# A change to a kernel

A Trainium2 kernel in Tile. Each change is traced through the code before it is run; then its result is given, and at the end why.

## The inputs

From the reference program:

~~~python
D_MODEL = 1024
BATCH = 1
SEQ = 256
DEPTH = 1
DEC_BATCH = 1
DEC_SEQ = 2048
PAST_LEN = 512
GRID_W = 64
N_HEADS = 4
HEAD_DIM = 64
V_DIM = 2 * HEAD_DIM
ATTN_WIDTH = N_HEADS * V_DIM
QK_WIDTH = N_HEADS * 2 * HEAD_DIM
N_FOUR_GROUPS = 4
FOUR_GROUP = 128
FOUR_WIDTH = N_FOUR_GROUPS * FOUR_GROUP
PROJ_WIDTH = 2 * QK_WIDTH + ATTN_WIDTH + FOUR_WIDTH
MIX_WIDTH = ATTN_WIDTH + FOUR_WIDTH
D_FF = 4 * D_MODEL
ROPE_BASE = 10000.0
ROPE_AXIS_DIM = HEAD_DIM // 2
Q_BLOCK = 128
EPS = 1e-6
kernel_name = "hybrid_diffattn_fnet_prefix_dit_step"
_drawn_inputs = setup_inputs
def setup_inputs(seed: int = 0) -> dict:
    key = jax.random.key(seed)
    ks = jax.random.split(key, 24)
    f32 = jnp.float32
    nrm = lambda k, shape, s: (jax.random.normal(k, shape, f32) * s)
    return {
        'x_prompt': nrm(ks[0], (BATCH, SEQ, D_MODEL), 1.0),
        'x_sample': nrm(ks[1], (DEC_BATCH, DEC_SEQ, D_MODEL), 1.0),
        'c': nrm(ks[2], (DEC_BATCH, D_MODEL), 1.0),
        'cache_k': nrm(ks[3], (DEC_BATCH, DEPTH, PAST_LEN, N_HEADS, 2, HEAD_DIM), 1.0),
        'cache_v': nrm(ks[4], (DEC_BATCH, DEPTH, PAST_LEN, N_HEADS, V_DIM), 1.0),
        'c_ctx': nrm(ks[5], (D_MODEL,), 1.0),
        'w_mod': nrm(ks[6], (DEPTH, D_MODEL, 6 * D_MODEL), 0.5 * D_MODEL ** -0.5),
        'b_mod': nrm(ks[7], (DEPTH, 6 * D_MODEL), 0.02),
        'norm1_g': 1.0 + nrm(ks[8], (DEPTH, D_MODEL), 0.02),
        'w_in': nrm(ks[9], (DEPTH, D_MODEL, PROJ_WIDTH), D_MODEL ** -0.5),
        'q_norm_g': 1.0 + nrm(ks[10], (DEPTH, HEAD_DIM), 0.02),
        'k_norm_g': 1.0 + nrm(ks[11], (DEPTH, HEAD_DIM), 0.02),
        'lambda_q1': nrm(ks[12], (DEPTH, HEAD_DIM), 0.1),
        'lambda_k1': nrm(ks[13], (DEPTH, HEAD_DIM), 0.1),
        'lambda_q2': nrm(ks[14], (DEPTH, HEAD_DIM), 0.1),
        'lambda_k2': nrm(ks[15], (DEPTH, HEAD_DIM), 0.1),
        'subln_g': 1.0 + nrm(ks[16], (DEPTH, V_DIM), 0.02),
        'w_four': nrm(ks[17], (DEPTH, N_FOUR_GROUPS, FOUR_GROUP, FOUR_GROUP), FOUR_GROUP ** -0.5),
        'w_out': nrm(ks[18], (DEPTH, MIX_WIDTH, D_MODEL), MIX_WIDTH ** -0.5),
        'norm2_g': 1.0 + nrm(ks[19], (DEPTH, D_MODEL), 0.02),
        'w1': nrm(ks[20], (DEPTH, D_MODEL, D_FF), D_MODEL ** -0.5),
        'w2': nrm(ks[21], (DEPTH, D_FF, D_MODEL), D_FF ** -0.5),
    }
def setup_inputs(seed=0):
    import zlib
    import numpy as np
    out = dict(_drawn_inputs(seed))
    spreads = {}
    factors = {'cache_k': 4.783,
     'cache_v': 4.024,
     'norm1_g': 3.117,
     'q_norm_g': 8.0,
     'k_norm_g': 2.759,
     'lambda_q1': 8.0,
     'lambda_k1': 3.667,
     'lambda_q2': 64.0,
     'lambda_k2': 8.0,
     'subln_g': 23.943,
     'norm2_g': 6.17}
    for name, (base, spread) in spreads.items():
        noise = np.random.default_rng([zlib.crc32(name.encode()), seed]).standard_normal(out[name].shape)
        drawn = base * np.exp(spread * noise) if base else spread * noise
        out[name] = __import__('jax').numpy.asarray(drawn.astype(out[name].dtype))
    for name, factor in factors.items():
        out[name] = (out[name] * factor).astype(out[name].dtype)
    return out
~~~

## The kernel

This version passes the check below. Parts that the changes do not touch are left out, as marked.

~~~python
import math
from contextlib import ExitStack
import numpy as np
import concourse.bass as bass
import concourse.tile as tile
from concourse import mybir
from concourse.masks import make_identity
F32 = mybir.dt.float32
F32R = mybir.dt.float32r
AF = mybir.ActivationFunctionType
ALU = mybir.AluOpType
AX = mybir.AxisListType
PSUM = bass.MemoryType.PSUM
DRAM = bass.MemoryType.DRAM
P = 128
D = 1024
KD = D // P
# ... lines 18 to 22 left out
DFF = 4096
# ... lines 24 to 26 left out
TSTEP, AVS = 5.2, 6
FULL = (4, 14)
PSCALE = 512 / math.sqrt(256 * 128)
def f32(ap):
    return ap.bitcast(F32)
def body(tc, a, out):
    nc = tc.nc
    ctx = ExitStack()
    with ctx:
# ... lines 36 to 55 left out
        ident = cst("ident", [P, P])
# ... lines 57 to 61 left out
        modc = cst("modc", [P, 48, 2])
        scale1 = cst("scale1", [P, KD, 2])
        scale2 = cst("scale2", [P, KD, 2])
# ... lines 65 to 146 left out
        def mk_gate(pps, dst, c0, s, halves=(0, 1)):
            for hf in halves:
                pg = pps.tile([P, 512], F32, tag="pg", name=f"pg{c0}_{s}_{hf}", bufs=1)
                for j in range(4):
                    col = modc[:, c0 + hf * 4 + j, s:s + 1]
                    nc.tensor.matmul(pg[:, j * P:(j + 1) * P], col.to_broadcast([P, P]), ident, start=True, stop=True)
                nc.scalar.copy(dst[:, hf * 512:hf * 512 + 512], pg)
        def norm(pool, xt, nm, dst=None):
            junk = pool.tile([P, D], mybir.dt.bfloat16, tag="nsq", name=f"nsq{nm}", bufs=1)
# ... lines 156 to 158 left out
            rs = pool.tile([P, 1], F32, tag="nrs", name=f"nrs{nm}")
            pow_mhalf(rs, ss, 1)
            nc.vector.tensor_scalar_mul(xt if dst is None else dst, xt, rs)
        def mod_T(pool, pps, xn, scale, shift0, s, nm, bufs=1):
            hT = pool.tile([P, KD, P], F32, tag="hT", name=f"hT{nm}", bufs=bufs)
            for b in range(2):
                pt = pps.tile([P, 4, P], F32, tag="pt", name=f"pt{nm}_{b}")
# ... lines 166 to 168 left out
                for j in range(4):
                    k = b * 4 + j
                    nc.scalar.activation(hT[:, k, :], pt[:, j, :], AF.Identity,
                                         bias=modc[:, shift0 + k, s:s + 1], scale=scale[:, k, s:s + 1])
            return hT
        right = ExitStack()
        with ExitStack() as c1:
            p1 = c1.enter_context(tc.tile_pool(name="p1", bufs=2))
            wp = c1.enter_context(tc.tile_pool(name="p1w", bufs=1))
            pp = c1.enter_context(tc.tile_pool(name="p1p", bufs=2, space=PSUM))
            pps = c1.enter_context(tc.tile_pool(name="p0p", bufs=1, space=PSUM))
# ... lines 180 to 182 left out
            def t2r(nm):
                return po.tile([P, 512], F32R, tag="t2r", name=nm, bufs=6)
            X, HH, PJ, RS, QK = {}, {}, {}, {}, {}
# ... lines 186 to 203 left out
            def squares(i, m, single=False):
                if m == 0:
                    RS[i] = (p1.tile([P, 16], F32, tag="qss", name=f"qss{i}"), p1.tile([P, 16], F32, tag="qrs", name=f"qrs{i}"))
                ss, rs = RS[i]
                sq = t2(f"sq{i}_{m}")
                nc.scalar.activation(sq, PJ[i, m], AF.Square)
                nc.vector.tensor_reduce(ss[:, m * 8:m * 8 + 8], sq.rearrange("p (g d) -> p g d", d=64), axis=AX.X, op=ALU.add)
                c = slice(m * 8, m * 8 + 8) if single else slice(0, 16)
                if m == 1 or single:
                    nc.vector.tensor_scalar(ss[:, c], ss[:, c], 1.0 / 64, EPS, op0=ALU.mult, op1=ALU.add)
                    nc.gpsimd.tensor_tensor(rs[:, c], ss[:, c], mhalf[:, c], op=ALU.pow)
# ... lines 215 to 219 left out
            def qk_post(i, ms=(0, 1), dst=None):
# ... lines 221 to 224 left out
                rs = RS[i][1]
# ... lines 226 to 254 left out
            def head_T(src, nm):
                pt = pp.tile([P, 4, P], F32, tag="pt", name=f"pt{nm}")
# ... lines 257 to 259 left out
                ptf = pt.rearrange("p h t -> p (h t)")
# ... lines 261 to 344 left out
            with tc.manual_schedule():
                with tc.tile_pool(name="p0r", bufs=3) as rows, tc.tile_pool(name="p0m", bufs=KD - 3, side="right") as more:
# ... lines 347 to 356 left out
                    pt0 = [pp.tile([P, 4, P], F32, tag="pt", name=f"pta0_{b}") for b in range(2)]
# ... lines 358 to 375 left out
                with tc.tile_pool(name="p0h", bufs=6, reuse_waits="tile") as halves:
# ... lines 377 to 414 left out
                    pt1 = [pp.tile([P, 4, P], F32, tag="pt", name=f"pta1_{b}") for b in range(2)]
# ... lines 416 to 438 left out
                po = c1.enter_context(tc.tile_pool(name="p1o", bufs=2, reuse_waits="tile"))
# ... lines 440 to 449 left out
            wm, LAST = None, N1 - 1
# ... lines 451 to 557 left out
        with ExitStack() as c2:
            yp = c2.enter_context(tc.tile_pool(name="f_y", bufs=1, side="right", reuse_waits="tile"))
            ft = c2.enter_context(tc.tile_pool(name="f_t", bufs=2, reuse_waits="tile"))
            fw = c2.enter_context(tc.tile_pool(name="f_w", bufs=1, reuse_waits="tile"))
            pp = c2.enter_context(tc.tile_pool(name="f_p", bufs=2, space=PSUM, reuse_waits="tile"))
# ... lines 563 to 573 left out
            def pab(nm):
                return pp.tile([P, 512], F32, tag="ab", name=f"pab{nm}", bufs=5)
# ... lines 576 to 617 left out
            def even_odd(n, t):
                d, T = DD[n], n // P // 2
# ... lines 620 to 633 left out
            def prep(n):
                for _ in range(min(n, len(PREP))):
                    fn, *args = PREP.pop(0)
                    fn(*args)
            def head_T2(m, pt):
                for h in range(H):
                    nc.tensor.transpose(pt[:, h * P:h * P + P], qko[m][:, h * P:h * P + P], ident)
                return [f32(x).rearrange("p (h t) -> p h t", h=H) for x in split(pt, f"qkT{LAST}_{m}")]
            with tc.manual_schedule():
                ptq = [pp.tile([P, 512], F32, tag="y", name=f"pt{LAST}_{m}", bufs=3) for m in range(2)]
# ... lines 644 to 646 left out
                jm, k0, kn = (fw.tile([P, P], F32, tag=x, name=x) for x in ("jm", "k0", "kn"))
                for t in (jm, k0, kn):
                    nc.gpsimd.memset(t, 0.0)
                nc.gpsimd.tensor_copy(jm[:, 1:P], ident[:, P - 1:0:-1])
                nc.gpsimd.tensor_copy(k0[:, 0:1], ident[:, 0:1])
                nc.gpsimd.tensor_scalar(kn[:, 0:1], ident[:, 0:1], -1.0, 0.0, op0=ALU.mult, op1=ALU.add)
# ... lines 653 to 667 left out
                A = [None] * 4
# ... lines 669 to 682 left out
                for nm in ("c256", "s256", "c1024", "s1024", "c512", "s512"):
                    MT[nm] = [dft(m, nm, t) for t, m in enumerate(mats[nm])]
# ... lines 685 to 690 left out
                for g in range(4):
                    B = ab(g, 1, [O[t] for t in range(4)], so, 512, "o")
# ... lines 693 to 702 left out
                for n, (ea, ma, eb, mb), w, p in (
# ... lines 704 to 707 left out
                    for g in range(4):
# ... lines 709 to 714 left out
                        if n == "e" and g == 0:
                            q_store(LAST, parts[1])
# ... lines 717 to 722 left out
        with ExitStack() as c3_:
            aks = [kv_even.enter_context(tc.tile_pool(name="a_ke", bufs=1, side="right", reuse_waits="tile")),
                   c3_.enter_context(tc.tile_pool(name="a_ko", bufs=1, side="right", reuse_waits="tile"))]
# ... lines 726 to 728 left out
            pS = c3_.enter_context(tc.tile_pool(name="a_ps", bufs=1, space=PSUM, reuse_waits="tile"))
# ... lines 730 to 756 left out
            class Group:
                def __init__(self, hd, g):
                    self.hd, self.g, self.nm = hd, g, f"{hd.nm}_{g}"
                    self.S, self.mx, self.sm, self.p0, self.p1, self.tot = {}, {}, {}, {}, {}, {}
                    self.pt, self.A = {}, {}
                    self.po = None
# ... lines 763 to 770 left out
                def bank(self, nm, tag):
                    if self.edge is not None:
                        self.edge += 1
                        tag = "pt" if self.edge % 7 > 4 else "S"
# ... lines 775 to 777 left out
                def fill(self, j, m, b):
# ... lines 779 to 784 left out
                    S = self.bank(f"S{self.nm}_{j}_{m}_{b}", "S")
# ... lines 786 to 793 left out
                def exp(self, j, m, b):
# ... lines 795 to 807 left out
                    nc.scalar.activation(dst, S, AF.Exp, bias=self.mx[j][:, m, 6:7], accum_out=self.sm[j][:, m, b:b + 1])
# ... lines 809 to 830 left out
                def tr(self, kb):
                    if not kb:
                        self.edge = -1 if self.last else None
                    pt = self.bank(f"pt{self.nm}_{kb}", "pt")
                    for t in range(2):
                        for j in range(2):
                            c = (t * 2 + j) * P
                            nc.tensor.transpose(pt[:, c:c + P], self.p0[j][:, (kb + t) * P:(kb + t + 1) * P], ident)
                    self.pt[kb] = pt
                def ah(self, kb):
                    full = kb in self.hd.vf
                    t = at.tile([P, 512], F32 if full else F32R, tag="af" if full else "ah", name=f"ah{self.nm}_{kb}", bufs=2 if full else 4)
                    nc.scalar.copy(t, self.pt[kb])
                    self.A[kb] = [t]
                def al(self, kb):
                    t = at.tile([P, 512], F32R, tag="al", name=f"al{self.nm}_{kb}", bufs=4)
                    nc.vector.tensor_sub(t, self.pt[kb], f32(self.A[kb][0]))
                    self.A[kb].append(t)
                def mul(self, kb):
                    if self.po is None:
                        self.po = pS.tile([P, 512], F32, tag="po", name=f"po{self.nm}")
                    A = self.A.pop(kb)
                    for t in range(2):
# ... lines 854 to 857 left out
                        if len(A) == 1:
                            nc.tensor.matmul(self.po[:, 0:256], self.hd.vf[kb][:, t, :], A[0][:, c], start=first, stop=last)
                        else:
                            mm3(self.po[:, 0:256], self.hd.V[:, kb + t, 0, :], self.hd.V[:, kb + t, 1, :], A[0][:, c], A[1][:, c], first, last)
                def o1(self):
                    self.oT = at.tile([P, 256], F32, tag="oT", name=f"oT{self.nm}")
                    nc.scalar.copy(self.oT, self.po[:, 0:256])
                def o2(self):
                    for j in range(2):
                        nc.tensor.transpose(self.po[:, 256 + j * P:256 + j * P + P], self.oT[:, j * P:j * P + P], ident)
                def o3(self):
                    self.o = at.tile([P, 256], F32, tag="o", name=f"o{self.nm}")
                    nc.vector.tensor_copy(self.o, self.po[:, 256:512])
                def o4(self):
                    osq = at.tile([P, P], F32, tag="osq", name=f"osq{self.nm}", bufs=1)
                    self.oss = at.tile([P, 4], F32, tag="oss", name=f"oss{self.nm}")
                    for j in range(2):
                        nc.scalar.activation(osq, self.o[:, j * P:j * P + P], AF.Square, accum_out=self.oss[:, j:j + 1])
# ... lines 876 to 883 left out
            class Prompt(Group):
# ... lines 885 to 887 left out
                def scores(self, j):
                    self.S[j] = self.bank(f"S{self.nm}_{j}", "pt")
# ... lines 890 to 896 left out
                def exp(self, j):
# ... lines 898 to 900 left out
                    for m, d in enumerate((self.p0[j], self.p1[j])):
                        nc.scalar.activation(d, S[:, m * 256:m * 256 + 256], AF.Exp, bias=self.tl[j][:, m:m + 1],
                                             accum_out=self.tl[j][:, 2 + m:3 + m])
# ... lines 904 to 910 left out
                def ah(self):
                    t = at.tile([P, 512], F32R, tag="ahp", name=f"ah{self.nm}", bufs=1)
                    nc.scalar.copy(t, self.pt[0])
                    self.A[0] = [t]
                def al(self):
                    t = at.tile([P, 512], F32R, tag="alp", name=f"al{self.nm}", bufs=1)
                    nc.vector.tensor_sub(t, self.pt[0], f32(self.A[0][0]))
                    self.A[0].append(t)
                def mul(self):
                    self.po = self.bank(f"po{self.nm}", "pt")
                    super().mul(0)
                def o2(self):
                    self.po = self.bank(f"oo{self.nm}", "pt")
                    super().o2()
            ev = []
            def add(t, fn, *args):
                ev.append((t, len(ev), fn, args))
            T = TSTEP
            u = T / 5.0
            def load_wout():
# ... lines 931 to 934 left out
                for n, k in ((0, 0), (0, 1), (1, 2), (1, 3), (2, 4), (2, 5), (2, 6), (2, 7)):
                    w = f32(ts[n])[:, k % 2 * D:k % 2 * D + D] if n < 2 else f32(ts[n])[:, (k - 4) * D:(k - 3) * D]
                    nc.sync.dma_start(w, wv[:, k, :])
                    WOUT.append(w)
            for h in range(H):
                hd, hp = Head(0, h), Head(1, h)
                base = h * 32 * T
                add(base - 18 * T + 0.7 if h else -3.04 * T, hd.load_k)
                add(base - 14 * T + 0.7 if h else 0.9 * T, hd.load_v)
                add(base - 13 * T + 0.7 if h else 0.91 * T, hp.load_k)
                add(base - 13 * T + 0.71 if h else 0.92 * T, hp.load_v)
                gp, r = Prompt(hp, 0), base + 10 * T
                add(r - 2 * T, gp.qload)
                for j in range(2):
                    for t, fn in ((5.25, gp.scores), (5.85, gp.rowmax), (6.33, gp.exp), (8.0, gp.combine)):
                        add(r + t * u, fn, j)
                    r += 2 * T
                for t, fn, *args in ((5.25, gp.tr, 0), (6.33, gp.ah), (6.95, gp.al), (15.25, gp.mul), (16.33, gp.o1),
                                     (25.25, gp.o2), (25.9, gp.o3), (27.32, gp.o4), (28.557, gp.o5), (29.0, gp.o6)):
                    add(r + t * u, fn, *args)
                for g in range(hd.ng):
                    gr = Group(hd, g)
                    add(base - 2 * T + 0.6 * u if base else -3.03 * T, gr.qload)
                    for st in range(4):
                        j, m = divmod(st, 2)
                        t0 = base + st * T
                        for b in range(hd.nbk):
                            add(t0 - T + (0.76 + 0.66 * b) * u, gr.fill, j, m, b)
                            add(t0 - T + (1.26 + 0.66 * b) * u, gr.rowmax, j, m, b)
# ... lines 964 to 968 left out
                    for q in range(4):
                        w = base + (AVS + q) * T
# ... lines 971 to 976 left out
                        for n, kb in enumerate(order):
# ... lines 978 to 981 left out
                            add(w + T + (3.9 + 0.01 * n) * u, gr.mul, kb)
                    w = base + (AVS + 5) * T + 1.0 * u
                    for t, fn in ((0, gr.o1), (0.4, gr.o2), (0.75, gr.o3), (2.32, gr.o4), (3.557, gr.o5), (4.0, gr.o6)):
                        add(w + t * u, fn)
                    base += 4 * T
            add(base - 16 * T, load_wout)
            with tc.manual_schedule():
                for _, _, fn, args in sorted(ev, key=lambda e: (e[0], e[1])):
                    fn(*args)
        ORDER = (1, 6, 2, 7, 5, 4, 3)
        NF = DFF // P // 2
        w1s = a["w1"][0].rearrange("(k p) f -> p k f", p=P)
        RAW, HR = {}, {}
        def bf(q):
            b, f = divmod(q, NF)
            return b, (NF - 1 - f if b % 2 else f)
        def raw(nm, src):
            t = ms1.tile([P, 512], F32, tag="raw", name=nm, bufs=8)
            nc.sync.dma_start(t.rearrange("p (k f) -> p k f", f=src.shape[-1]) if len(src.shape) == 3 else t, src)
            return t
        def w_load(q):
            RAW[q] = {}
            for n in range(2):
                c0 = n * (DFF // 2) + bf(q)[1] * P
                for m in range(2):
                    nm = f"a{n + 1}{m + 1}"
                    RAW[q][nm] = raw(f"{nm}_{q}", w1s[:, 4 * m:4 * m + 4, c0:c0 + P])
        def hr_load(nm, src):
            t = ms1.tile([P, 4, 384], F32, tag="hr", name=nm, bufs=3)
            nc.sync.dma_start(t, src)
            return t
        def h_load(b, p):
            HR[b, p] = hr_load(f"hr{b}_{p}", hop[p][b])
# ... lines 1015 to 1018 left out
        def op(nm, shared=True):
# ... lines 1020 to 1029 left out
        def t_prep(n):
# ... lines 1031 to 1033 left out
            hi, lo = op(f"T{n}", n % (16 + AHEAD) < OPB)
            nc.scalar.copy(hi, src)
            nc.vector.tensor_sub(lo, src, f32(hi))
            TO[n] = hi, lo
        def s_load(m):
            i, r = divmod(m, 12)
            b, c = divmod(r, 4)
            SR[m] = hr_load(f"sr{m}", sop[PO[i]][b][:, 4 * c:4 * c + 4, :])
        def s_prep(m):
            src = SR[m // 2][:, m % 2 * 2:m % 2 * 2 + 2, :]
            pool, bufs = (ms2s, 2) if m % 3 < 2 else (own["t6"], 1)
            hi, lo = (pool.tile([P, 2, 384], F32R, tag=f"s{x}", name=f"s{x}{m}", bufs=bufs) for x in "hl")
            nc.scalar.copy(hi, src)
            nc.vector.tensor_sub(lo, src, f32(hi))
            SO[m] = hi, lo
        LEAD = 4
        NQ = 3 * NF
        TSETS = [b * NF + q for b, q0, w in ((0, 3, 5), (1, 1, 6), (2, 1, 5)) for q in range(q0, q0 + 2 * w, 2)]
        ITEMS = []
        for q in range(NQ):
            ITEMS += [(q, 1), (q, 6)] + ([(q - 1, 3)] if q else []) + [(q, 2), (q, 7), (q, 5), (q, 4)]
        ITEMS.append((NQ - 1, 3))
        def wset(q):
            return q - 1 if q and q % NF == 0 else q
        WO5, HO, LO = {}, {}, []
        LEFT = {1: "a11", 2: "a12", 3: "s4", 4: "a22", 5: "s1", 6: "s2", 7: "s3"}
        def w_cast(n):
            if n < len(ITEMS):
                q, p = wset(ITEMS[n][0]), ITEMS[n][1]
                if (q, p) not in WO5:
                    WO5[q, p] = op(f"W{q}_{p}")
                    nc.scalar.copy(WO5[q, p][0], RAW[q][LEFT[p]])
                    LO.append((q, p))
        def w_low():
            for q, p in LO:
                hi, lo = WO5[q, p]
                nc.vector.tensor_sub(lo, RAW[q][LEFT[p]], f32(hi))
            LO.clear()
# ... lines 1072 to 1077 left out
        def h_prep(b, p):
            src = HR.pop((b, p))
            pool = hpa if p in (1, 6) else hp
# ... lines 1081 to 1083 left out
                nc.scalar.copy(hi[:, c, :], t)
                nc.vector.tensor_sub(lo[:, c, :], t, f32(hi[:, c, :]))
            HO[b, p] = hi, lo
        def w_ahead():
            R = RAW[0]
            for n in (1, 2):
                R[f"s{n}"] = f32(ms2s.tile([P, 2, 384], F32R, tag="sl", name=f"wsa{n}", bufs=2)).rearrange("p a b -> p (a b)")[:, 0:512]
            nc.vector.tensor_add(R["s1"], R["a21"], R["a22"])
            nc.vector.tensor_sub(R["s2"], R["s1"], R["a11"])
            nc.vector.tensor_sub(R["a21"], R["a11"], R["a21"])
            R["s3"] = R["a21"]
        def mlp_ahead(part):
            if part == 0:
                for n in range(2):
# ... lines 1098 to 1110 stand in the diff
        fss = cst("fss", [P, 4])
        with ExitStack() as c4, ExitStack() as c4x, ExitStack() as c4w:
            t4 = c4.enter_context(tc.tile_pool(name="o_t", bufs=2, reuse_waits="tile"))
            wp = c4.enter_context(tc.tile_pool(name="o_w", bufs=1, reuse_waits="tile"))
            tx = c4x.enter_context(tc.tile_pool(name="o_x", bufs=2, reuse_waits="tile"))
            wp0 = c4w.enter_context(tc.tile_pool(name="o_w0", bufs=1, reuse_waits="tile"))
            pp = c4.enter_context(tc.tile_pool(name="o_p", bufs=2, space=PSUM, reuse_waits="tile"))
            g1 = [wp.tile([P, D], F32, tag=f"g1_{s}", name=f"g1_{s}") for s in range(2)]
            WO = [[[q.tile([P, 512], F32R, tag=f"wo{x}{hf}_{k}", name=f"wo{x}{hf}_{k}") for k in range(KD)] for x in "hl"]
                  for hf, q in ((0, wp0), (1, wp))]
            M, XT, XN, HT, PS = {}, {}, {}, {}, {}
            def w_split(hf):
                c = slice(hf * 512, hf * 512 + 512)
                wh, wl = WO[hf]
                for k in range(KD):
                    nc.scalar.copy(wh[k], WOUT[k][:, c])
                    nc.vector.tensor_sub(wl[k], WOUT[k][:, c], f32(wh[k]))
            def mix_load(i):
                src = a["x_prompt"][0][i * P:i * P + P] if i < 2 else a["x_sample"][0][i * P - NP:i * P - NP + P]
                if i == LAST:
                    XT[i] = [f32(ms2s.tile([P, 2, 384], F32R, tag="sh", name=f"xo{i}_{hf}", bufs=2)).rearrange("p a b -> p (a b)")[:, 0:512]
                             for hf in range(2)]
                    for hf in range(2):
                        nc.sync.dma_start(XT[i][hf], src[:, hf * 512:hf * 512 + 512])
                else:
                    XT[i] = tx.tile([P, D], F32, tag="x", name=f"xo{i}", bufs=3)
                    nc.sync.dma_start(XT[i], src)
                am = tx.tile([P, 512], F32, tag="am", name=f"am{i}")
                nc.sync.dma_start(am, att[i])
                mT = tx.tile([P, 8, P], F32, tag="mT", name=f"mT{i}")
                nc.sync.dma_start(mT[:, 4:8, :], four[:, i * P:i * P + P].rearrange("(k p) t -> p k t", p=P))
                M[i] = am, mT
            def mix(i):
                am, mT = M[i]
                pm = pp.tile([P, 4, P], F32, tag="pm", name=f"pmx{i}", bufs=1)
                for k in range(4):
                    nc.tensor.transpose(pm[:, k, :], am[:, k * P:k * P + P], ident)
                nc.scalar.activation(mT[:, 0:4, :], pm, AF.Copy, scale=cols[:, 96:97])
                mh = t4.tile([P, KD, P], F32R, tag="mh", name=f"mh{i}")
                ml = t4.tile([P, KD, P], F32R, tag="ml", name=f"ml{i}")
                nc.vector.tensor_copy(mh, mT)
                nc.vector.tensor_sub(ml, mT, f32(mh))
# ... lines 1153 to 1163 stand in the diff
                gt = t4.tile([P, 512], F32, tag="gt", name=f"gt{i}_{hf}")
                nc.vector.tensor_mul(gt, PS.pop((i, hf)), g1[s][:, hf * 512:hf * 512 + 512])
                nc.vector.tensor_add(x_half(i, hf), x_half(i, hf), gt)
            def x_store(i):
                if i == LAST:
                    for hf in range(2):
                        nc.sync.dma_start(xnew[i][:, hf * 512:hf * 512 + 512], XT[i][hf])
                else:
                    nc.sync.dma_start(xnew[i], XT[i])
            def x_norm(i):
                XN[i] = t4.tile([P, D], F32, tag="xn", name=f"xn{i}")
                norm(t4, XT[i], f"b{i}", XN[i])
            def finish(i):
                s = 1 if i < 2 else 0
                HT[i] = mod_T(t4, pp, XN.pop(i), scale2, 24, s, f"b{i}", bufs=4)
                t = i % NTH
                b, c = t // 3, slice(t % 3 * P, t % 3 * P + P)
                if i < NTH:
                    if t == NTH - 1:
                        for p, k in ((1, 0), (2, 4)):
                            nc.sync.dma_start(hop[p][b][:, :, c], HT[i][:, k:k + 4, :])
                    return
                ha, hb = HT.pop(t), HT.pop(i)
                b11, b21, b12, b22 = ha[:, 0:4, :], ha[:, 4:8, :], hb[:, 0:4, :], hb[:, 4:8, :]
                T = [t4.tile([P, 4, P], F32, tag="ht", name=f"ht{n}_{t}", bufs=6) for n in range(4)]
                nc.gpsimd.tensor_sub(T[0], b12, b11)
                nc.gpsimd.tensor_sub(T[1], b22, T[0])
                nc.gpsimd.tensor_sub(T[2], b22, b12)
                nc.gpsimd.tensor_sub(T[3], T[1], b21)
                for p, src in ((1, b11), (6, T[1]), (2, b21), (7, T[2]), (5, T[0]), (4, T[3]), (3, b22)):
# ... lines 1194 to 1222 stand in the diff
                        c4x.close()
# ... lines 1224 to 1248 stand in the diff
            pp = c5.enter_context(tc.tile_pool(name="m_p", bufs=2, space=PSUM, reuse_waits="tile"))
            PSB, U, G = {}, {}, {}
            def w_add(q, n):
                R = RAW[q]
                x, y, f = (("a21", "a22", nc.vector.tensor_add), ("s1", "a11", nc.vector.tensor_sub),
                           ("a11", "a21", nc.vector.tensor_sub), ("a12", "s2", nc.vector.tensor_sub))[n]
                t = t5.tile([P, 512], F32, tag=f"ws{n}", name=f"ws{n}_{q}", bufs=1)
                f(t, R[x], R[y])
                R[f"s{n + 1}"] = t
            TS = {}
            def ts_load(k):
                TS[k] = ms1.tile([P, 4, 384], F32, tag="hr", name=f"ts{k}", bufs=3).rearrange("p a b -> p (a b)").rearrange("p (n c) -> p n c", n=3)
                nc.sync.dma_start(TS[k][:, 0:2, :], w2s[:, 0, k, :].rearrange("p (n c) -> p n c", n=2))
                nc.sync.dma_start(TS[k][:, 2, :], w2s[:, 1, k, 512:1024])
# ... lines 1263 to 1267 left out
            def mms(q, p):
                b = q // NF
                bank = {1: "A", 2: "A", 6: "B", 7: "B", 5: "C", 3: "C", 4: "D"}[p]
                first = p in (1, 6, 5, 4)
                if first:
                    PSB[q, bank] = pp.tile([P, 384], F32, tag=f"p{bank}", name=f"p{bank}{q}")
                ps = PSB[q, bank]
                (wh, wl), (hh, hl) = WO5[wset(q), p], HO[b, p]
# ... lines 1276 to 1282 left out
            def squares():
                for q, nm, z in SQ:
                    g = t5.tile([P, 384], F32, tag=f"g{nm}", name=f"g{nm}_{q}")
                    nc.scalar.activation(g, z, AF.Relu)
                    nc.scalar.activation(g, g, AF.Square)
                    G[q, nm] = g
                SQ.clear()
            def post(q, p, ps):
                def new(nm):
                    U[q, nm] = t5.tile([P, 384], F32, tag=f"u{nm}", name=f"u{nm}_{q}")
                    return U[q, nm]
                if p == 1:
                    nc.scalar.copy(new("s"), ps)
                elif p == 6:
                    nc.vector.tensor_add(new("2"), ps, U[q, "s"])
                elif p == 2:
                    SQ.append((q, "11", ps))
                elif p == 7:
                    nc.vector.tensor_add(new("3"), ps, U[q, "s"])
                else:
                    z = new("z")
                    if p == 4:
                        nc.vector.tensor_sub(z, U[q, "3"], ps)
                    else:
                        nc.vector.tensor_add(z, ps, U[q, "3" if p == 5 else "2"])
                    SQ.append((q, {5: "22", 4: "21", 3: "12"}[p], z))
            def g_add(q, n):
                g11, g12, g21, g22 = (G[q, x] for x in ("11", "12", "21", "22"))
                t = t5.tile([P, 384], F32, tag="gs", name=f"gs{n}_{q}", bufs=4)
                if n == 0:
                    nc.gpsimd.tensor_add(t, g12, g22)
                elif n == 1:
                    nc.gpsimd.tensor_sub(t, G[q, 0], g11)
                elif n == 2:
                    nc.gpsimd.tensor_sub(t, g11, g12)
                else:
                    nc.gpsimd.tensor_sub(t, g21, G[q, 1])
                G[q, n] = t
            def g_stores(q, n):
                b, fp = bf(q)
# ... lines 1323 to 1393 stand in the diff
                        nxt = (q % NF - NF, p)
                        if nxt in ((-3, 5), (-3, 4), (-2, 1)):
                            h_load(b + 1, {5: 1, 4: 6, 1: 2}[p])
                        if nxt in ((-2, 2), (-2, 5)):
                            h_halves(b + 1, *{2: (7, "h"), 5: (5, "l")}[p])
                        if nxt in ((-1, 1), (-1, 6)):
                            h_load(b + 1, {1: 4, 6: 3}[p])
                    if q in TSETS and p == 6:
                        ts_load(TSETS.index(q))
                    if q - 1 in TSETS and p == 1:
                        ts_sum(TSETS.index(q - 1))
                    if q - 1 in TSETS and p == 7:
                        k = TSETS.index(q - 1)
                        nc.sync.dma_start(tsum[k], TS.pop(k))
                    if q and p in (2, 7, 5, 4):
                        if p == 2:
                            squares()
# ... lines 1411 to 1415 left out
                    if q == NQ - 1 and p == 7:
# ... lines 1417 to 1420 left out
                    if q == NQ - 1 and p == 4:
# ... lines 1422 to 1425 left out
                squares()
                s_prep(1)
                g_stores(NQ - 2, 1)
                g_stores(NQ - 1, 0)
                for n in range(4):
                    g_add(NQ - 1, n)
                g_stores(NQ - 1, 1)
        with ExitStack() as c6:
            wk = own["wk"] = c6.enter_context(tc.tile_pool(name="y_w", bufs=2, reuse_waits="tile"))
            t6 = own["t6"] = c6.enter_context(tc.tile_pool(name="y_t", bufs=2, reuse_waits="tile"))
            pp = c6.enter_context(tc.tile_pool(name="y_p", bufs=2, space=PSUM, reuse_waits="tile"))
            g2 = [wk.tile([P, D], F32, tag=f"g2_{s}", name=f"g2_{s}", bufs=1) for s in range(2)]
            UU, U3, X, ST = {}, {}, {}, []
            def target(p, t):
                return {2: (t, 0), 5: (t + NTH, 1), 3: (t, 1), 4: (t + NTH, 0)}.get(p)
# ... lines 1441 to 1446 left out
            def y_post(i, b, j, ps):
# ... lines 1448 to 1466 left out
                tt, hf = target(p, t)
                s = 1 if tt < 2 else 0
                nc.vector.tensor_mul(c, c, g2[s][:, hf * 512:hf * 512 + 512])
                nc.vector.tensor_add(c, c, X[j])
                dst = out[0][0][tt * P:tt * P + P] if s else out[1][0][tt * P - NP:tt * P - NP + P]
                ST.append((dst[:, hf * 512:hf * 512 + 512], c))
# ... lines 1473 to 1477 left out
            for i in range(7):
                for k in range(16):
# ... lines 1480 to 1483 left out
                    elif k < AHEAD:
# ... lines 1485 to 1487 left out
            with tc.manual_schedule():
                pend, NM, loaded, KS = None, 7 * 24, 4, []
                for i in range(7):
                    for b in range(3):
                        ps = [pp.tile([P, 512], F32, tag="ps", name=f"ps{i}_{b}_{j}", bufs=6) for j in range(3)]
                        for k in range(16):
                            n, m = i * 16 + k, (i * 3 + b) * 8 + k // 2
                            for x in PREP.get((i, b, k), ()):
                                while loaded < 112 and loaded <= x + BLOCKS.get(PO[loaded // 16], 3):
# ... lines 1497 to 1517 left out
                            if i == 0 and b == 1 and k in (2, 6, 10, 14):
                                s, hf = divmod(k // 4, 2)
                                mk_gate(pp, g2[s], 40, s, (hf,))
# ... lines 1521 to 1537 left out
def _consts():
# ... lines 1539 to 1549 left out
    def odd(n, rows, scale):
# ... lines 1551 to 1554 left out
        return c * scale, s * scale
# ... lines 1556 to 1561 left out
    def part(v):
        b = v.astype(np.float32).view(np.uint32)
        return ((b + 0x7ff + ((b >> 12) & 1)) & np.uint32(0xfffff000)).view(np.float32)
    for n in ("2048", "1024", "512", "256"):
        for x in "cs":
            v = k[x + n]
            k[x + n] = np.stack([part(v), part(v - part(v))], 1)
# ... lines 1569 to 1572 left out
_OUTS = [(1, NP, D), (1, NS, D), (NP, 512), (NP, 512)]
def _build(nc, inputs):
# ... lines 1575 to 1581 left out
    outs = [nc.dram_tensor(f"out_{i}", s, F32, kind="ExternalOutput").ap() for i, s in enumerate(_OUTS)]
# ... lines 1583 to 1593 left out
~~~

## The check

Each version is built for the chip and then run in the instruction-level simulator with its race detector on. The run must end, and the outputs must be finite and agree with the reference within bounds. A version can fail by a data race, a semaphore race, a deadlock, NaN or inf, wrong values, a read of memory that it has not written, or a refusal by the build. The simulator fills memory that was never written with NaN and refuses most reads of bytes that still belong to an earlier tile. Tile gives a tile its slot at its first write; tiles of one tag take their slots in the order in which the code first writes them, while other ready work may be reordered; a deadlock over slots is found when the kernel is built. The race detector takes semaphore waits and drains, with what follows from them, as order. Queue order serves between TensorE's matmuls and transposes, except in the row-tile case below; on another engine it does not order a compute instruction's write after an earlier compute instruction's read, whatever the distance. It also counts as data races, when nothing orders them, two engines on one PSUM bank and 32-partition quadrant, reads included; two matmuls from different row tiles of one tiling mode into one bank and quadrant; and two Pool instructions in which different Q7 cores both read or both write the same 16 partitions, the cores being counted from each operand's start partition. A wait on an engine's compute instruction covers its earlier compute instructions. Most reads of SBUF or PSUM bytes last written under another tensor's name are refused, padding included.

## Change 1, to the kernel above

~~~diff
--- before.py
+++ after.py
@@ -1098,13 +1098,16 @@
                     h_prep(0, ORDER[n])
                     w_cast(n)
                     w_low()
-                w_cast(2)
-                w_low()
-            else:
+            elif part == 1:
                 for n in range(2):
                     h_load(0, ORDER[n + 3])
+                w_cast(2)
                 w_cast(3)
+            else:
                 w_low()
+                R = RAW[0]
+                nc.vector.tensor_sub(R["a12"], R["a12"], R["s2"])
+                R["s4"] = R["a12"]
         NTH = NT // P // 2
         seq = [i + s * NTH for i in range(NTH) for s in range(2)]
         LAST = seq[-1]
@@ -1153,11 +1156,13 @@
                 M[i] = mh, ml
             def x_half(i, hf):
                 return XT[i][hf] if i == LAST else XT[i][:, hf * 512:hf * 512 + 512]
-            def out_mm(i, hf):
+            def out_mm(i, hf, k0=0, k1=KD):
                 mh, ml = M[i]
-                po = PS[i, hf] = pp.tile([P, 512], F32, tag="po", name=f"po4_{i}_{hf}", bufs=3)
+                if not k0:
+                    PS[i, hf] = pp.tile([P, 512], F32, tag="po", name=f"po4_{i}_{hf}", bufs=3)
+                po = PS[i, hf]
                 wh, wl = WO[hf]
-                for k in range(KD):
+                for k in range(k0, k1):
                     mm3(po, mh[:, k, :], ml[:, k, :], wh[k], wl[k], k == 0, k == KD - 1)
             def out_post(i, hf):
                 s = 1 if i < 2 else 0
@@ -1194,29 +1199,42 @@
                     nc.sync.dma_start(hop[p][b][:, :, c], src)
             with tc.manual_schedule():
                 N4 = len(seq)
-                mix_load(seq[0])
-                mix_load(seq[1])
+                s0, s1, s2 = seq[:3]
+                mix_load(s0)
+                mix_load(s1)
+                mix(s0)
                 w_split(0)
-                mix(seq[0])
-                out_mm(seq[0], 0)
-                mk_gate(pp, g1[1], 16, 1)
-                mix(seq[1])
+                out_mm(s0, 0, 0, 4)
+                mix(s1)
+                out_mm(s0, 0, 4)
+                mk_gate(pp, g1[1], 16, 1, (0,))
                 w_split(1)
                 kv_even.close()
                 ms1 = ctx.enter_context(tc.tile_pool(name="m_s1", bufs=2, side="right"))
                 ms2s = ctx.enter_context(tc.tile_pool(name="m_s2s", bufs=2, side="right", reuse_waits="tile"))
-                mix_load(seq[2])
-                out_mm(seq[1], 0)
-                mk_gate(pp, g1[0], 16, 0)
-                out_post(seq[0], 0)
-                out_mm(seq[0], 1)
-                out_post(seq[1], 0)
-                for n, i in enumerate(seq):
-                    if n > 1:
-                        out_mm(i, 0)
-                    if n and n + 1 < N4:
+                mix_load(s2)
+                out_mm(s1, 0)
+                mk_gate(pp, g1[0], 16, 0, (0,))
+                out_post(s0, 0)
+                out_mm(s0, 1)
+                mk_gate(pp, g1[1], 16, 1, (1,))
+                out_post(s1, 0)
+                mix(s2)
+                out_post(s0, 1)
+                x_store(s0)
+                x_norm(s0)
+                mix_load(seq[3])
+                out_mm(s1, 1)
+                mk_gate(pp, g1[0], 16, 0, (1,))
+                out_post(s1, 1)
+                x_store(s1)
+                x_norm(s1)
+                finish(s0)
+                for n, i in enumerate(seq[2:], 2):
+                    out_mm(i, 0)
+                    if n < N4 - 1:
                         mix(seq[n + 1])
-                    if 0 < n < N4 - 2:
+                    if n < N4 - 2:
                         mix_load(seq[n + 2])
                     if n == N4 - 1:
                         c4w.close()
@@ -1224,25 +1242,26 @@
                         ms2 = ctx.enter_context(tc.tile_pool(name="m_s2", bufs=2, side="right", reuse_waits="tile"))
                         c5r = ExitStack()
                         hpa = c5r.enter_context(tc.tile_pool(name="m_ha", bufs=1, side="right", reuse_waits="tile"))
+                    out_post(i, 0)
+                    if n == N4 - 1:
                         mlp_ahead(0)
-                    if n > 1:
-                        out_post(i, 0)
-                    if n:
-                        finish(seq[n - 1])
-                        out_mm(i, 1)
+                    finish(seq[n - 1])
+                    out_mm(i, 1)
                     if n == N4 - 1:
                         mlp_ahead(1)
                     out_post(i, 1)
+                    if n == N4 - 1:
+                        mlp_ahead(2)
                     x_store(i)
                     if n < N4 - 1:
                         x_norm(i)
-                    if n == N4 - 4:
+                    if n == N4 - 7:
                         w_load(0)
-                        for p in ORDER[:3]:
-                            h_load(0, p)
-                        w_load(1)
+                    if n in (N4 - 6, N4 - 5, N4 - 4):
+                        h_load(0, ORDER[n - N4 + 6])
                     if n == N4 - 3:
                         w_ahead()
+                        w_load(1)
         with c5r, ExitStack() as c5:
             hp = c5.enter_context(tc.tile_pool(name="m_h", bufs=1, reuse_waits="tile"))
             t5 = c5.enter_context(tc.tile_pool(name="m_t", bufs=2, reuse_waits="tile"))
@@ -1323,71 +1342,85 @@
                 for p, x in (((1, "11"), (4, "22"), (2, "21")) if n == 0 else ((5, 0), (6, 1), (7, 2), (3, 3))):
                     nc.sync.dma_start(sop[p][b][:, fp, :], G[q, x])
             FIN = {}
+            def flat(nm):
+                return ms1.tile([P, 4, 384], F32, tag="hr", name=nm, bufs=3).rearrange("p a b -> p (a b)")
             def fin_norm():
                 rs = fss[:, 3:4]
+                xn = FIN["x"] = flat("xnf")
                 for hf in range(2):
-                    junk = t5.tile([P, 384], F32, tag="gs", name=f"nsqf{hf}", bufs=4).bitcast(mybir.dt.bfloat16)[:, 0:512]
-                    nc.scalar.activation(junk, XT[LAST][hf], AF.Square, accum_out=fss[:, hf:hf + 1])
+                    nc.scalar.activation(xn[:, hf * 512:hf * 512 + 512], XT[LAST][hf], AF.Square, accum_out=fss[:, hf:hf + 1])
                 nc.vector.tensor_add(fss[:, 2:3], fss[:, 0:1], fss[:, 1:2])
                 nc.vector.tensor_scalar(fss[:, 2:3], fss[:, 2:3], 1.0 / D, EPS, op0=ALU.mult, op1=ALU.add)
                 pow_mhalf(rs, fss[:, 2:3], 1)
-                xn = f32(hp.tile([P, 4, 384], F32R, tag="mhh3", name="xnf")).rearrange("p a b -> p (a b)")
+            def fin_scale():
                 for hf in range(2):
-                    nc.vector.tensor_scalar_mul(xn[:, hf * 512:hf * 512 + 512], XT[LAST][hf], rs)
-                FIN["x"] = xn
-            def flat(nm):
-                return ms1.tile([P, 4, 384], F32, tag="hr", name=nm, bufs=3).rearrange("p a b -> p (a b)")
-            def fin_T():
-                h = FIN["h"] = flat("hf")[:, 0:1024].rearrange("p (k t) -> p k t", t=P)
-                for n, (bank, k0, k1) in enumerate((("C", 0, 3), ("D", 3, 6), ("D", 6, 8))):
-                    pt = pp.tile([P, 384], F32, tag=f"p{bank}", name=f"ptf{n}")
-                    for k in range(k0, k1):
-                        nc.tensor.transpose(pt[:, (k - k0) * P:(k - k0 + 1) * P], FIN["x"][:, k * P:(k + 1) * P], ident)
-                    for k in range(k0, k1):
-                        nc.scalar.activation(h[:, k, :], pt[:, (k - k0) * P:(k - k0 + 1) * P], AF.Identity,
-                                             bias=modc[:, 24 + k, 0:1], scale=scale2[:, k, 0:1])
+                    nc.vector.tensor_scalar_mul(FIN["x"][:, hf * 512:hf * 512 + 512], XT[LAST][hf], fss[:, 3:4])
+            def fin_T(n):
+                if n == 0:
+                    FIN["h"] = flat("hf")[:, 0:1024].rearrange("p (k t) -> p k t", t=P)
+                h = FIN["h"]
+                bank, k0, k1 = (("C", 0, 3), ("D", 3, 6), ("D", 6, 8))[n]
+                pt = pp.tile([P, 384], F32, tag=f"p{bank}", name=f"ptf{n}")
+                for k in range(k0, k1):
+                    nc.tensor.transpose(pt[:, (k - k0) * P:(k - k0 + 1) * P], FIN["x"][:, k * P:(k + 1) * P], ident)
+                for k in range(k0, k1):
+                    nc.scalar.activation(h[:, k, :], pt[:, (k - k0) * P:(k - k0 + 1) * P], AF.Identity,
+                                         bias=modc[:, 24 + k, 0:1], scale=scale2[:, k, 0:1])
             FC = slice(2 * P, 3 * P)
             def fin_load():
                 FIN["a"] = flat("haf")[:, 0:1024].rearrange("p (n k t) -> p n k t", n=2, t=P)
                 for n, p in enumerate((1, 2)):
                     nc.sync.dma_start(FIN["a"][:, n], hop[p][2][:, :, FC])
-            def fin_sums():
-                T = flat("tf").rearrange("p (n k t) -> p n k t", n=3, t=P)
+            def fin_sums(n):
                 b11, b21, b12, b22 = FIN["a"][:, 0], FIN["a"][:, 1], FIN["h"][:, 0:4, :], FIN["h"][:, 4:8, :]
-                nc.gpsimd.tensor_sub(T[:, 0], b12, b11)
-                nc.gpsimd.tensor_sub(T[:, 1], b22, T[:, 0])
-                nc.gpsimd.tensor_sub(b12, b22, b12)
-                nc.gpsimd.tensor_sub(T[:, 2], T[:, 1], b21)
-                FIN["t"] = ((5, T[:, 0]), (6, T[:, 1]), (7, b12), (4, T[:, 2]), (3, b22))
+                if n == 0:
+                    T = FIN["T"] = flat("tf").rearrange("p (n k t) -> p n k t", n=3, t=P)
+                    nc.vector.tensor_sub(T[:, 0], b12, b11)
+                    nc.vector.tensor_sub(T[:, 1], b22, T[:, 0])
+                else:
+                    T = FIN["T"]
+                    nc.vector.tensor_sub(b12, b22, b12)
+                    nc.vector.tensor_sub(T[:, 2], T[:, 1], b21)
+                    FIN["t"] = ((5, T[:, 0]), (6, T[:, 1]), (7, b12), (4, T[:, 2]), (3, b22))
             def fin_store():
                 for p, t in FIN["t"]:
                     nc.sync.dma_start(hop[p][2][:, :, FC], t)
-            FINISH = {1: (fin_norm,), 3: (fin_T,), 4: (fin_load,), 6: (fin_sums,), 7: (fin_store,)}
+            FINISH = {10: (fin_norm, ()), 12: (fin_scale, ()), 13: (fin_T, (0,)), 14: (fin_T, (1,)), 15: (fin_T, (2,)),
+                      16: (fin_load, ()), 19: (fin_sums, (0,)), 21: (fin_sums, (1,)), 22: (fin_store, ())}
+            def casts(n):
+                return n + LEAD + 1 if n > 6 else (4, 5, 6, 7, 8, 10, 11)[n]
+            NCAST = [4]
             with tc.manual_schedule():
-                w_cast(LEAD)
                 for n, (q, p) in enumerate(ITEMS):
                     b, last = q // NF, q % NF == NF - 1 and q // NF < 2
-                    w_low()
-                    w_cast(n + LEAD + 1)
-                    squares()
                     if n < 4:
                         h_prep(0, ORDER[n + 2])
-                        if n + 5 < 7:
+                        if n < 2:
                             h_load(0, ORDER[n + 5])
+                    w_low()
+                    while NCAST[0] < casts(n):
+                        w_cast(NCAST[0])
+                        NCAST[0] += 1
+                    squares()
                     ps = mms(q, p)
-                    for fn in FINISH.get(n, ()):
-                        fn()
+                    fn, args = FINISH.get(n, (None, ()))
+                    if fn:
+                        fn(*args)
                     if n == 5:
                         h_prep(0, 3)
+                    early = q == 0 and p == 6
+                    if early:
+                        post(q, p, ps)
                     nw = q + 1
-                    if p == 1 and wset(q) == q:
+                    if q and p == 1 and wset(q) == q:
                         w_add(q, 3)
                     if nw < NQ and wset(nw) == nw:
-                        for x in {6: (0, 1), 2: (2,)}.get(p, ()):
+                        for x in ({7: (0, 1), 5: (2,)} if q == 0 else {6: (0, 1), 2: (2,)}).get(p, ()):
                             w_add(nw, x)
                     if p == 7 and q + 2 < NQ and wset(q + 2) == q + 2:
                         w_load(q + 2)
-                    post(q, p, ps)
+                    if not early:
+                        post(q, p, ps)
                     if last:
                         h_prep(b + 1, p)
                     if b < 2:
~~~

### Trace

1. Hunks in order.
 - mlp_ahead: three parts. Part 0 loses `w_cast(2)`/`w_low()`; part 1 gets h_load ×2, `w_cast(2)`, `w_cast(3)`; part 2 does `w_low()` and an in-place `a12 -= s2`, with `R["s4"] = R["a12"]`.
 - out_mm: split by k range, tile "po" (bufs 3) made at k0 = 0.
 - Prologue: first two blocks unrolled, mk_gate by halves, ms1/ms2s opened at the same place.
 - Loop from n = 2; w_load(0) at N4-7, h_loads at N4-6..N4-4, w_load(1) at N4-3 after w_ahead.
 - fin_*: xn moves from "mhh3" to an "hr" slot; squares go into xn; scale, T and sums are split; sums move from gpsimd to vector; FINISH moves to n = 10..22.
 - Main loop: cast schedule `casts(n)`, h_load for n < 2, early post for (0,6), w_add timing for q = 0.

2. Item numbering. ITEMS for q = 0: (0,1),(0,6),(0,2),(0,7),(0,5),(0,4) = 0..5. q = 1: (1,1) 6, (1,6) 7, (0,3) 8, (1,2) 9, (1,7) 10, (1,5) 11, (1,4) 12. q = 2: 13 (2,1), 14 (2,6), 15 (1,3), 16 (2,2), 17 (2,7), 18 (2,5), 19 (2,4). q = 3: 20 (3,1), 21 (3,6), 22 (2,3). NF = 4096/128/2 = 16.

3. Casts. Part 0 casts items 0 and 1 (p 1 and 6, a11 and s2), part 1 casts items 2 and 3 (p 2: a12, p 7: s3). Part 2's `w_low()` writes lo for p 2 from RAW a12 and for p 7 from s3, then alters a12. The p 2 hi cast is on ScalarE and reads a12 before the vector write; Tile's tracked dependencies order this WAR. Low reads a12 before the overwrite on the same VectorE queue, and Tile tracks that too. s4 = a12 − s2 matches w_add n = 3 ("a12","s2"). s2 is still R["s2"] in the ms2s "sl" tile from w_ahead. Is that tile still held? Two "sl" allocations with bufs=2; the next "sl" writer is h_halves, late. Fine.

4. Loop skips w_add(0,3) by `if q and p == 1`. Formerly n = 0 did w_add(0,3); LEFT[3] is s4, first cast at item 8. R["s4"] exists from part 2. The a12 buffer is "raw", bufs=8: order w_load(0) a11,a12,a21,a22 for n = 0, m = 0,1 : names a11, a12, a21, a22, so four per load. w_load(1) takes 4 more, w_load(2) at (0,7), n = 3, overwrites slots of q 0's raws. That is the suspicion: a12 of q 0 must be read by cast of (0,3) before its slot passes to w_load(2).

5. Casts by n: casts(0..6) = 4,5,6,7,8,10,11; casts(7) = 12. NCAST begins at 4. n = 0: nothing. n = 1: cast 4. n = 2: 5. n = 3: 6. n = 4: 7. n = 5: 8 and 9. n = 6: 10. n = 7: 11. Then casts 4 = (0,5) s1, 5 = (0,4) a22, 6 = (1,1) a11, 7 = (1,6) s2, 8 = (0,3) s4, 9 = (1,2), 10 = (1,7), 11 = (1,5).
 Cast 8 comes at n = 5, the w_load(2) DMA into q 0's raw slots at n = 3, in code order before it. Does the slot release of a12_0 include a read that is later in code? Releases depend on all accessors. a12_0 is read at n = 5 (hi copy) and n = 6 (w_low). If the DMA waits for that release, is it a deadlock under manual_schedule? The DMA sits on the SP queue at n = 3; what must precede the n = 5 cast?

6. In the old code the same kind of lookup: a22_0 is read by w_cast(5). Old: w_cast(n+5) at n = 0 gives 5, so a22's hi was cast at n = 0 and low at n = 1; s3 aliases a21_0, cast in part 1. So before, every q 0 raw was done by n = 1, and s4 lived in its own "ws3" tile. Now a22_0 is cast at n = 2 and its low at n = 3 by w_low, before w_load at n = 3 (w_load comes after w_low in the body). s1_0 = ? w_ahead writes s1 into ms2s "sl" (n in 1,2: s1, s2). So only a12_0 is late.

7. Slot order of "raw" under rotation: a11_0, a12_0, a21_0, a22_0, a11_1, … a22_1, then a11_2 (slot of a11_0), a12_2 (slot of a12_0). a12_2 would need a12_0 released at the low of cast 8, issued at n = 6 by w_low. SP queue is in order: a12_2's DMA would block SP until then. What SP issues after it in code order, and what do the instructions up to n = 6's w_low need?
 From n = 3 after w_load(2): SP work at n ≥ 4. The code before n = 6's w_low includes n = 4 and n = 5: h_preps at n < 4 for ORDER[2..5], and `h_prep(0, 3)` at n = 5. Their h_loads: ORDER[0..2] before, ORDER[3], ORDER[4] in part 1, ORDER[5], ORDER[6] at n = 0, 1. All are issued on SP before the n = 3 w_load. h_load(0,3) at n = 1 needs an "hr" slot of 3.
 
8. "hr" count: h0..h2 (p 1,6,2) loaded before; part 0 h_preps 0,1; part 1 loads p 7, 5 in slots 0,1; n = 0 h_prep(p 2) before h_load(4), slot 2; n = 1 h_prep(p 7), then h_load(3), slot 0. Good. At n = 2 h_prep(p 5), n = 3 h_prep(p 4), n = 5 h_prep(0,3). In the old code h_load(0,3) also came at n = 1.
 Thus nothing in n = 4..6 before the low of cast 8 needs SP work issued after n = 3's w_load. At n = 5, cast 9 reads a12_1, loaded by w_load(1). At n = 4, w_add(1,2) (p = 5, q = 0) reads a11_1, a21_1: loaded. So no runtime cycle.

9. Would the builder refuse? Tile gives the slot at the first write. Under tc.manual_schedule order is as written; ms1 is a pool without `reuse_waits="tile"`, unlike most others. The slot for a12_2 is needed when its DMA at n = 3 is scheduled, while a12_0's release depends on a cast at n = 5, written later. The scheduler's stage 1A "allocates slots from free pool or emits wait conditions". With code order kept, a tile's first write whose slot is released only by instructions traced later on cannot be placed: if the order is fixed globally, the DMA blocks behind itself. If only per-engine order is fixed, it can be placed after, since ScalarE and VectorE streams can go on past. The manual_schedule semantics are unseen.

10. Does the passing code contain a forward wait of this type? Main loop, steady state in the old code: w_load(q+2) at (q,7). Item index of (q,7) for q ≥ 1: 7q+3 (q = 1: 10). Casts at that n reach n+5 = 15, i.e. cast 15 = (1,3), s4, own tile. w_add(q,3) at p == 1 reads a12_q. (1,4) = 12 reads a22, done. Low of item 15 is written at the next n, but from ws3. a22's low was long done. So no forward wait on raw there.
 "hr" in the fin code: flat("xnf") at n = 10, "hf" 13, "haf" 16, "tf" 19; with bufs=3, tf takes xnf's slot, last read by fin_T(2) at n = 15. Fine. ts_load: TSETS = 0*16+q for q in 3,5,..: first at q = 3, p 6: n = 21. ts_load(0) takes slot of "hf", which fin_store at n = 22 reads (b12 = p 7 and b22). ITEMS[21] = (3,6): ts_load(0) is issued on SP at n = 21, before fin_store at n = 22 on SP, which reads "hf". SP's ts_load DMA waits for hf's release, and the release needs fin_store's DMA on the same SP queue, behind it. That is a cycle on one queue, if the slot is hf's.

11. Check slots: hr sequence: h(1),h(6),h(2),h(7),h(5),h(4),h(3) = indices 0..6; xnf 7, hf 8, haf 9, tf 10, ts0 11. Index 11 reuses index 8 = hf under three slots in rotation. If slots go by which is free instead: after xnf is released (n = 15), tf takes it at n = 19 as the sole free one. At n = 21 all of hf, haf, tf are live: haf last read at fin_sums(1). Order within n = 21: FINISH[21] `fin_sums(1)` runs right after mms, ts_load at the tail, after it. So haf is released (b21 read by T[:,2], b11 earlier) by then. A free-pool allocator gives haf's slot; a strict rotation would give hf's. Stage 1A is "allocate slots from free pool", so haf's slot serves, and there is no cycle. Then at n = 22 fin_store releases hf and tf; next ts_load at q = 5.

12. By the same free-pool rule, step 7's raw: at n = 3 free slots are a11_0 (cast in part 0; also read in w_ahead; lasts: low in part 0), a21_0 (low in part 2), a22_0 (low at n = 3). a12_0 is held until n = 6. w_load(2) needs four slots: three free and one not. Slots of q 1 are live: a11_1 is cast at n = 3 with low at n = 4, w_add(1,2) at n = 4 reads a11_1 and a21_1. a22_1: w_add(1,0) at n = 3 is done just before, but cast 12 = (1,4) reads it at n = 8. So whichever rule applies, the fourth DMA at n = 3 needs a release by instructions written later: at the earliest a11_1 at n = 4 or a12_0 at n = 6. a21_1: w_add(1,2) at n = 4.

13. Does that count as a deadlock? The later releasers are on ScalarE and VectorE, the DMA on SP; per-engine streams have no cycle (step 7), since nothing before them needs the waiting DMA. The fixed facts say tiles of one tag are first written in code order while other ready work may be reordered. That permits the casts to be scheduled past the blocked DMA, and w_load's later SP work waits harmlessly. The passing code's PSUM shows such forward need possibly too, but the lines left out prevent a check.

14. Early post at (0,6): post 6 is `tensor_add(u2, ps, U["s"])`, s written at n = 0. Before w_add. Harmless. w_add(1,0),(1,1) at n = 3 and (1,2) at n = 4; casts of (1,6) = 7 at n = 4 needs s2_1, written at n = 3. Cast 10 (1,7) s3 at n = 6, written n = 4. Cast 11 s1 at 7. ws tags, bufs=1: first q using them is 1. Good. op tiles for WO5: LO order is kept; each mms use: item 4 cast n = 1, low at n = 2, used at n = 4. Item 8 low at n = 6. Item 7: cast 4, low 5, used 7. Good.

15. fin: the junk write in xn precedes the scale's overwrite; fss[:,3:4] is written by pow. Square writes F32 into SBUF, legal. fin_T banks C, D at n = 13, 14, 15: bank C of item 15 (1,3) and 18, 19; pool pp bufs 2 × 4 tags = 8 banks. At n = 13 ptf0 "C": (1,C) opened by item 11 (p 5), its post also ran, (1,3) reopens C at 15. Fine. fin_store at 22 writes hop[p][2], read for b = 2 from item near 2·16·7. Part 1's h_load reads hop[7][0] and hop[5][0]. Good. Stores of x_store(LAST) do not alter XT.

16. Prologue. `mix(s2)` follows mix_load(s2). XT bufs 3: mix_load(seq[3]) takes s0's? index 3 takes slot 0, after x_store(s0), x_norm(s0) read it. M tags am/mT bufs 2: mix_load(s2) after mix(s0), mix(s1): fine; seq[3] takes s1's, done. mh bufs 2: mix(s2) reuses M[s0]; out_mm(s0,1) comes before. In the loop n = 2: mix(seq[3]) reuses mh of s1, whose out_mm(s1,1) is done. po bufs 3: (s0,0),(s1,0),(s0,1) live; post(s0,0) before out_mm(s1,1). Then n = 2's (s2,0) follows. "pg" bufs 1 is copied each time. g1[0] half 0 before out_post(s0,0), s = 1 if i < 2: s0 = seq[0] = 0, seq[1] = NTH, so s0 uses g1[1] half 0, s1 uses g1[0]. out_post(s0,1) follows g1[1] half 1. Fine. seq[2] = 1 uses g1[1].
 h_loads at N4-6.. need hop p 1,6,2 b = 0 complete: hop[.][0] for t = 0..2 is stored by finish of seq index 5, in n = 6's pass. NT = 2304, NTH = 9, N4 = 18: n = 12. Done before. w_load(0) at n = 11. ms1 opened. Good.

17. Weighing. Values and orders trace clean; the riskiest accesses are a12_0's late read against w_load(2), closed across engines by step 7, and ts_load(0) against fin_store, closed by haf's slot being free when `fin_sums(1)` precedes it. Under strict rotation the latter would deadlock at build; that residue is the main doubt. The forecast is a pass.

Verdict before the run: it passes the check (chance of passing: 60 in 100).

### Result

The version deadlocked.

~~~text
DeadlockException: Deadlock detected!
Tile ws0_2_17561 (needed by I-17562, InstTensorTensor from kernel.py::1275) is waiting for a slot of tag 'ws0' of pool 'm_t' (bufs=1); all of that tag's slots are held by ws0_1_17455.
Tile a22_3_17642 (needed by I-17643, InstDMACopy from kernel.py::1000) is waiting for a slot of tag 'raw' of pool 'm_s1' (bufs=8); all of that tag's slots are held by a11_2_17459, a11_3_17636, a12_2_17461, a12_3_17638, a21_2_17463, a21_3_17640, a22_1_17125, a22_2_17465.
If the tiles on a line above must be live at the same time, raise bufs= for their tag or give some of them another tag.
  line 1622, in kernel: with tile.TileContext(nc, schedule_with_timeline_sim=True) as tc:
~~~

## Trying a fix

`ws0_2` is the output of `w_add(2, 0)`; the single `ws0` slot is held by `ws0_1`, s1 of q = 1. Its last reads are the cast and low of item 11, (1,5). The loop stops below `casts(n)`, and `casts(7)` = 12, so item 11 is cast at n = 7 and its low waits for n = 8. `w_add(2, 0)` stands at n = 7, ahead of that low on VectorE: a cycle. The old `w_cast(n + LEAD + 1)` included its index, casting item 11 at n = 6. `a22_3` follows from it: `a22_1` needs item 12's low, which stands behind `w_add(2, 0)` on VectorE. The repair must have item 11 cast at n = 6 and restore the inclusive bound afterwards, since (2,5), item 18, meets `w_add(3, 0)` at n = 14 likewise. More `ws0` buffers would cost space.

~~~diff
--- before.py
+++ after.py
@@ -1389,5 +1389,5 @@
                       16: (fin_load, ()), 19: (fin_sums, (0,)), 21: (fin_sums, (1,)), 22: (fin_store, ())}
             def casts(n):
-                return n + LEAD + 1 if n > 6 else (4, 5, 6, 7, 8, 10, 11)[n]
+                return n + LEAD + 2 if n > 6 else (4, 5, 6, 7, 8, 10, 12)[n]
             NCAST = [4]
             with tc.manual_schedule():
~~~

Casts 10 and 11 now fall at n = 6, their lows at n = 7 before `w_add(2, 0)`; from n = 7 on the newest cast is n + 5, as in the passing kernel. `a22_1` gets its low at n = 8, before `w_load(3)` at n = 10. Operand sets from the left-out `op` run ahead at most to item n + 5, likely as before. The remaining risk is a fault in the new final-block steps that the deadlock hid. Chance of passing: 85 in 100.

The patched version passed the check.

The run confirms that moving the casts back to six items removes the cycle, and that no second fault stood behind it for the check, though the patched version was not run on a chip. The patch cures the fault and adds no wait beyond the dependencies. It gives up the lag of one item from n = 6 on, while the delayed casts up to n = 5 stay. The entry 12 and the later bound were not tested alone. The forecast's "likely as before" for `op` rests on left-out lines.

## Why change 1 failed

The rule that decides the case is that a tile of a tag with bufs=1 gets its slot only when the last accessor of the earlier tile, here a reader, has released it. Where that reader and the next first write are on one engine under `tc.manual_schedule()`, the reader has to be written first. The rule comes from the message and the code. Before the change, `w_low()` at the top of each item, with a cast one item earlier, kept that order.

On a chip. The build stops while the instructions are being ordered, so no program exists and nothing reaches a chip.

The trace in hindsight. Step 14 went wrong: "Cast 11 s1 at 7. ws tags, bufs=1: first q using them is 1. Good." It checked only the first user of each `ws` tag, not the next writer. Step 5 had already printed the item at which that cast falls, and `{6: (0, 1), 2: (2,)}` puts the next write of the tag at the same item.

Step 10 is true of the old loop that it set out to examine, but the trace never repeated that steady-state check for the new casts.

Steps 12 and 13 followed a forward wait on `raw` between different engines; the message lists `a22_2` among slot holders, so that wait did not stop the build, and the patched version passed with it.

Step 15 is inexact in saying that (1,3) reopens bank C: `first = p in (1, 6, 5, 4)` leaves p = 3 out, so item 15 goes on in the tile that (1,5) opened. It also counts item 19 under bank C, although (2,4) writes bank D. This did not cause the failure.

Step 17 is wrong that the orders trace clean, since it rests on step 14, and it placed the main doubt on `ts_load`. The patched version left those lines alone and passed, so `ts_load(0)` ahead of `fin_store` does not stall, as step 11 had argued from the free slot.

To carry over. When a cast schedule is rewritten, compare old and new item numbers at the seam with the inclusive or exclusive bound. For each tag, find the earlier tile whose slot a new first write must take, which with bufs=1 is the tile just before. Under `tc.manual_schedule()`, where a reader of that tile is on the same engine as the write, it has to be written first; where it is on another engine, it must not depend on anything queued behind the waiting write.
